# A change to a kernel

A Trainium2 kernel in raw Bass. Each change is traced through the code before it is run; then its result is given, and at the end why.

## The inputs

From the reference program:

~~~python
D_MODEL = 1024
BATCH = 1
SEQ = 512
DEPTH = 2
HEAD_DIM = 64
ROPE_THETA = 10000.0
EPS = 1e-6
NEG_INF = -1e30
Q_BLOCK = 128
MLA_HEADS = 8
MLA_Q_RANK = 256
MLA_KV_RANK = 128
MLA_NOPE_DIM = 64
MLA_ROPE_DIM = 32
MLA_V_DIM = 64
DIL_PATTERNS = ((128, 1), (512, 4), (2048, 16))
DIL_HEADS_PER_GROUP = 4
DIL_HEADS = DIL_HEADS_PER_GROUP * len(DIL_PATTERNS)
BAND_BLOCK = 128
NA_HEADS = 8
NA_KH = 8
NA_KW = 16
GRID_W = 64
N_BRANCH = 3
D_FF = -(-(8 * D_MODEL) // (3 * 256)) * 256
A_COLS = MLA_Q_RANK + MLA_KV_RANK + MLA_ROPE_DIM
B_COLS = 3 * DIL_HEADS * HEAD_DIM
C_COLS = 3 * NA_HEADS * HEAD_DIM
G_COLS = N_BRANCH * D_MODEL
IN_COLS = A_COLS + B_COLS + C_COLS + G_COLS
IN_SPLITS = (MLA_Q_RANK, MLA_Q_RANK + MLA_KV_RANK, A_COLS, A_COLS + B_COLS, A_COLS + B_COLS + C_COLS)
A_OUT = MLA_HEADS * MLA_V_DIM
B_OUT = DIL_HEADS_PER_GROUP * HEAD_DIM
C_OUT = NA_HEADS * HEAD_DIM
N_MIXERS = 2
N_RET = (DEPTH + 1) // 2
N_LRU = DEPTH // 2
RET_HEADS = D_MODEL // 256
def setup_inputs(seed=0):
    out = dict(first_inputs(seed))
    for name, value in second_inputs(seed + 1).items():
        if name != "x":
            out[name + "_2"] = value
    return out
def setup_inputs(seed=0):
    import zlib
    import numpy as np
    out = dict(_drawn_inputs(seed))
    spreads = {}
    factors = {'g_mix': 7.623, 'g_q': 8.0, 'g_kv': 8.0, 'lru_gate_b_2': 23.541, 'g_ffn': 3.283}
    for name, (base, spread) in spreads.items():
        noise = np.random.default_rng([zlib.crc32(name.encode()), seed]).standard_normal(out[name].shape)
        drawn = base * np.exp(spread * noise) if base else spread * noise
        out[name] = __import__('jax').numpy.asarray(drawn.astype(out[name].dtype))
    for name, factor in factors.items():
        out[name] = (out[name] * factor).astype(out[name].dtype)
    return out
~~~

## The kernel

This version passes the check below. Parts that the changes do not touch are left out, as marked.

~~~python
from contextlib import ExitStack
import concourse.bass as bass
import numpy as np
from concourse import mybir
from concourse.alu_op_type import AluOpType as ALU
ACTF = mybir.ActivationFunctionType
AX = mybir.AxisListType
F32 = mybir.dt.float32
F32R = mybir.dt.float32r
S = 512
D = 1024
KT = D // 128
# ... lines 13 to 16 left out
A_COLS = 416
# ... lines 18 to 82 left out
class Due:
    def __init__(self):
        self.events = None
def when(ev):
    if ev is None:
        return 0.0
    if isinstance(ev, Due):
        return None if ev.events is None else when(ev.events)
# ... lines 91 to 94 left out
def need(*events):
    return ("need", list(events))
# ... lines 97 to 104 left out
class Queue:
# ... lines 106 to 108 left out
    def wait(self, *events):
        for ev in events:
            if ev is None:
                continue
            if isinstance(ev, Due):
                assert ev.events is not None, "not queued yet"
                self.wait(ev.events)
                continue
            if isinstance(ev, list):
                self.wait(*ev)
                continue
            counter, value = ev
            if self.waited.get(counter, 0) < value:
                self.items.append((None, counter.sem, value))
                self.waited[counter] = value
                self.ready = max(self.ready, when(ev))
    def do(self, call, *args, sig=None, by=1, **kw):
        self.clock = max(self.clock, self.ready) + cost(call, args)
        if sig is None:
            self.items.append((call, args, kw, None, 0))
            return None
        self.items.append((call, args, kw, sig.sem, by))
        sig.value += by
        sig.times[sig.value] = self.clock + (2.2 if by == 16 else self.late)
        return (sig, sig.value)
    def replay(self, engine):
        for it in self.items:
            if it[0] is None:
                engine.wait_ge(it[1], it[2])
            else:
                call, args, kw, sem, by = it
                ins = call(*args, **kw)
                if sem is not None:
                    ins.then_inc(sem, by)
class Ring:
    def __init__(self, slots, free, cap):
        self.slots, self.free, self.cap, self.held = slots, free, cap, 0
# ... lines 146 to 149 left out
    def take(self):
# ... lines 151 to 153 left out
        return i, self.slots[i], ev
    def give(self, i, *events):
        self.held -= 1
        self.free.append((i, list(events)))
# ... lines 158 to 165 left out
class Program:
    def __init__(self, nc, inp, out, ctx, mem, order, sems):
# ... lines 168 to 171 left out
        self.pe, self.act, self.dve, self.sp = (Queue() for _ in range(4))
        self.pool = Queue(1.0)
        self.T, self.A, self.V, self.G, self.Y = nc.tensor, nc.scalar, nc.vector, nc.gpsimd, nc.sync
# ... lines 175 to 178 left out
    def count(self, name):
        if name not in self.counts:
            self.counts[name] = Count(self.ctx.enter_context(self.nc.semaphore(name)))
        return self.counts[name]
    def f(self, place, *dims):
        return self._view(F32, place, dims)
# ... lines 185 to 207 left out
    def taker(self, start, end):
        at = [start]
        def take(*dims):
            p = self.region(at[0], int(np.prod(dims)))
            at[0] += (p.size + 7) // 8 * 8
            assert at[0] <= end, (at[0], end)
# ... lines 214 to 217 left out
    def mm3(self, out, wh, wl, xh, xl, first, last, sig=None):
        pe, T = self.pe, self.T
        pe.do(T.matmul, out, wh, xh, start=first, stop=False)
        pe.do(T.matmul, out, wh, xl, start=False, stop=False)
        return pe.do(T.matmul, out, wl, xh, start=False, stop=last, sig=sig)
# ... lines 223 to 239 left out
    def w_load(self, upto=None):
        while self.w_loads < min(len(self.w_plan), self.w_prep + (upto or self.NSLOT), self.w_prep + self.NSLOT):
# ... lines 242 to 244 left out
            self.sp.wait(self.w_raw_free[s])
            dst = self.f(self.w_raw[s], *src.shape[1:])
            self.w_loaded.append(self.sp.do(self.Y.dma_start, dst, src, sig=self.w_dma[s], by=16))
# ... lines 248 to 305 left out
    def n_group(self, src, acts, nk, width, tokens, mid=None, per=None):
        slots, done = [], [None] * 4
        per = per or min(nk, 512 // width)
        for k0 in range(0, nk, 2):
# ... lines 310 to 312 left out
            for b in range(4):
                if k0 == 0:
                    slots += yield from self.g_banks(1)
# ... lines 316 to 318 left out
                for k in ks:
                    s, hi, lo = chunks[k]
                    self.pe.wait(acts.ready[k])
                    ev = self.mm3(slots[b][1][:, 0:width], tokens(acts.hi[:, k, :], b), tokens(acts.lo[:, k, :], b),
                                  hi[:, k % per, :], lo[:, k % per, :], k == 0, k == nk - 1,
                                  sig=self.count("pe_gemm") if k == ks[-1] and (k == nk - 1 or b == 3) else None)
                done[b] = ev
# ... lines 326 to 332 left out
        return slots, done
# ... lines 334 to 341 left out
    def setup(self):
# ... lines 343 to 345 left out
        self.XT = f(KT, S)
        self.HH, self.HL = f(KT, S), f(KT, S)
        self.acts_h = Acts(self.r(self.HH, KT, S), self.r(self.HL, KT, S), KT)
# ... lines 349 to 361 left out
        self.e_ident = self.sp.do(self.Y.dma_start, self.c["ident"], self.inp["consts"][:, 0:128],
                                  sig=self.count("ident_dma"), by=16)
        self.e_small = self.sp.do(self.Y.dma_start, self.f(s0, nsmall), self.inp["small"],
                                  sig=self.count("small_dma"), by=16)
        self.one = self.f(f(1), 1)
        self.half_neg = self.f(f(8), 8)
        self.e_one = self.pool.do(self.G.memset, self.one, 1.0, sig=self.count("pool_set"))
        self.e_half = self.pool.do(self.G.memset, self.half_neg, -0.5, sig=self.count("pool_set"))
# ... lines 370 to 390 left out
        self.e_out = []
# ... lines 392 to 400 left out
        self.e_const = self.sp.do(self.Y.dma_start, self.f(c0, nconst)[:, 128:], self.inp["consts"][:, 128:],
                                  sig=self.count("const_dma"), by=16)
# ... lines 403 to 406 left out
    def norm_tile(self, m, g, ev_x, e_g=None):
        A, V, act, dve = self.A, self.V, self.act, self.dve
        x = self.f(self.XT, KT, S)[:, m, :]
# ... lines 410 to 421 left out
    def double_gain(self):
        yield need(self.e_small)
        self.dve.wait(self.e_small)
        return self.dve.do(self.V.tensor_tensor, self.gg, self.c["g_final"], self.c["norm_g"][:, 0:8], ALU.mult,
                           sig=self.count("sp"))
    def norm_tile2(self, m, g1, ev_x):
        out = self.norm_tile(m, self.gg, ev_x, self.e_gg)
        return out + [self.squares(m, self.f(self.XT, KT, S)[:, m, :], ev_x, 1, g1[:, m:m + 1])]
# ... lines 430 to 440 left out
        def add(e_acc):
            yield need(e_sq, e_acc)
            dve.wait(e_sq, e_acc)
            return dve.do(self.V.tensor_tensor, acc, acc, sq, ALU.add, sig=self.count("acc"))
# ... lines 445 to 450 left out
    def norm_stats(self, parts, dst, ms, phases=False, n=0):
        pe, T, dve = self.pe, self.T, self.dve
        width = 8 if phases else 4
        events = [e for _, e in parts]
        yield need(events)
        i, ps = yield from self.t_bank()
        pe.wait(events, self.e_one)
        for b in range(width):
            for x, (a, _) in enumerate(parts):
                st = a[:, 128 * b:128 * b + 128] if b < 4 else a[:, b - 4::4]
                ev = pe.do(T.matmul, ps[:, b:b + 1], st, self.one, start=x == 0, stop=x == len(parts) - 1,
# ... lines 462 to 465 left out
        if n == 0:
            readers, self.r_free = self.r_free, []
            dve.wait(ev, readers)
            e = dve.do(self.V.tensor_scalar, ms[:, 0:width], ps[:, 0:width], 1.0 / D, EPS, ALU.mult, ALU.add,
# ... lines 470 to 472 left out
            e = self.pool.do(self.G.tensor_tensor, dst[:, 0:width], ms[:, 0:width], self.half_neg[:, 0:width],
# ... lines 474 to 478 left out
        e = dve.do(self.V.tensor_scalar, ms, ps[:, 0:4], 1.0 / D, None, ALU.mult, sig=self.count("dve_ms"))
# ... lines 480 to 496 left out
    def norm(self, phases=False):
        self.e_r = self.spawn(self.norm_stats(self.sums[0], self.R, self.ms, phases))
        self.e_rb = self.spawn(self.row_form(self.R, self.e_r, self.RB, self.rb_free))
    def load_x(self, g):
        sp, pe, T = self.sp, self.pe, self.T
        xn = self.f(self.M, 4, D)
        xin = self.inp["x"].rearrange("o (b p) d -> p (o b) d", p=128)
        xt = self.f(self.XT, KT, S)
        loads = []
        for c in range(4):
            loads.append(sp.do(self.Y.dma_start, xn[:, :, 256 * c:256 * c + 256], xin[:, :, 256 * c:256 * c + 256],
                               sig=self.count(f"x_dma{c}"), by=16))
            self.w_load(2 * c + 2)
        def tile(m, turned, ready, before):
# ... lines 511 to 513 left out
            for b in range(4):
                ev = pe.do(T.transpose, ps[:, 128 * b:128 * b + 128], xn[:, b, 128 * m:128 * m + 128], self.ident(),
                           sig=self.count("pe_small") if b == 3 else None)
            turned.events = ev
# ... lines 518 to 522 left out
            ready.events, self.acts_h.ready[m] = used[0], ready
            if m == KT - 1:
                for (_, due), (_, e1) in zip(sums, self.sums[0]):
                    due.events = e1
            return [e, used]
        for m in range(KT):
            turned, self.acts_h.ready[m] = Due(), Due()
            self.x_ready[m] = self.spawn(tile(m, turned, self.acts_h.ready[m], self.acts_h.ready[m - 2] if m > 1 else None))
        self.e_xn = turned
        sums = self.sums[0] = [(self.f(self.ACC, S), Due())]
    def spill_x(self):
        xt = self.f(self.XT, KT, S)
        def chain(m, ready):
            yield need(ready)
            self.sp.wait(ready)
            return self.sp.do(self.Y.dma_start, self.inp["x_scr"][m], xt[:, m, :], sig=self.count("x_spill"), by=16)
        self.e_spill = [self.spawn(chain(m, self.x_ready[m])) for m in range(KT)]
    def reload_x(self, free):
        xt = self.f(self.XT, KT, S)
        def chain(m):
            yield need(self.e_spill, free)
            self.sp.wait(self.e_spill, free)
            return self.sp.do(self.Y.dma_start, xt[:, m, :], self.inp["x_scr"][m], sig=self.count(f"x_load{m}"), by=16)
        self.x_ready = [self.spawn(chain(m)) for m in range(KT)]
    def merge(self, *groups):
# ... lines 548 to 561 left out
        while True:
# ... lines 563 to 566 left out
            if self.picks is None:
                now = self.pe.clock
                at = [(ready(s), n) for n, s in enumerate(live)]
                at = [x for x in at if x[0] is not None]
                assert at, [s[3] for s in live]
                side = min([x for x in at if live[x[1]][0] is None], default=None)
                able = [x for x in at if live[x[1]][0] is not None and x[0] <= now]
                if side and (side[0] <= now or not able and side[0] <= min(at)[0]):
# ... lines 575 to 577 left out
                else:
                    n = min(at)[1]
# ... lines 580 to 603 left out
    def spawn(self, gen):
        due = Due()
        def run():
            due.events = yield from gen
        self.spawned.append(run())
        return due
# ... lines 610 to 631 left out
    def rope_scaled(self):
        dve, V = self.dve, self.V
        yield need(self.e_r, self.e_const, self.rope_free)
        raw_b, raw_a = self.c["rope_b"], self.c["rope_a"]
        dve.wait(self.e_r, self.e_const, self.rope_free)
# ... lines 637 to 644 left out
    def proj_a(self, l):
        pe, act, dve, pool, T, A, V = self.pe, self.act, self.dve, self.pool, self.T, self.A, self.V
# ... lines 647 to 649 left out
        slots, done = yield from self.n_group(self.w_cols(w, 0, A_COLS), self.acts_h, KT, A_COLS,
# ... lines 651 to 657 left out
        def copies():
            for b in range(4):
                i, ps = slots[b]
                yield need(done[b], self.acc_free)
                act.wait(done[b])
# ... lines 663 to 672 left out
        def norms():
            r2 = self.R[:, 0:4].unsqueeze(1).to_broadcast([128, 2, 4])
            v = lambda o: sq[:, o:o + 8].rearrange("p (a b) -> p a b", a=2)
            yield need(e_sq, self.e_r)
            dve.wait(e_sq, self.e_r)
# ... lines 678 to 684 left out
            e = pool.do(self.G.tensor_tensor, sq[:, 8:16], sq[:, 0:8], self.half_neg, ALU.pow, sig=self.count("pool_a"))
# ... lines 686 to 747 left out
    def mla_v(self, l):
# ... lines 749 to 753 left out
        slots, done = yield from self.n_group(src, kv, 1, S,
                                       lambda x, b: x[:, 128 * b:128 * b + 128])
        hi, lo = self.r(self.a_v[0], 4, S), self.r(self.a_v[1], 4, S)
        self.a_v_ready = [self.evac_later(hi[:, b, :], lo[:, b, :], slots[b][1], done[b], give=(self.gb, slots[b][0]))
# ... lines 758 to 760 left out
    def evac(self, hi, lo, src, ev, scale=None, free=None):
        chain = self.evac_chain(hi, lo, src, ev, scale, free)
        while True:
            try:
                next(chain)
            except StopIteration as done:
                return done.value
    def evac_chain(self, hi, lo, src, ev, scale=None, free=None, give=None):
        act, dve, A, V = self.act, self.dve, self.A, self.V
# ... lines 770 to 783 left out
    def mla_q(self, l, g):
        act, dve, A, V = self.act, self.dve, self.A, self.V
        w = self.inp["w_uq"][l]
        yield need(self.acts_c.ready[0:2])
        slots, done = yield from self.n_group(self.w_cols(w, 384 * g, 384), self.acts_c, 2, 384,
# ... lines 789 to 793 left out
        def chain(b, before):
            i, ps = slots[b]
            p4 = ps[:, 0:384].rearrange("p (h c) -> p h c", h=4)
            yield need(done[b], free, before)
            act.wait(done[b], free)
# ... lines 799 to 804 left out
            dve.wait(done[b], e1, free, before)
# ... lines 806 to 848 left out
    def mla_scores(self, l):
        dve, act, V = self.dve, self.act, self.V
        NP = len(self.a_p)
        for u in range(32):
# ... lines 853 to 865 left out
            def chain(i, ps, k, ev, p_free):
                st = self.f(self.a_st, NP, 4)[:, k, :]
# ... lines 868 to 870 left out
                e1 = dve.do(V.tensor_reduce, st[:, 0:1], ps, AX.X, ALU.min, sig=self.count("a_min"))
                yield need(e1)
                act.wait(e1, p_free)
                e2 = act.do(self.A.activation, p, ps, ACTF.Exp, bias=st[:, 0:1], scale=-1.0, accum_out=st[:, 1:2],
# ... lines 875 to 878 left out
                e = dve.do(V.reciprocal, st[:, 2:3], st[:, 1:2], sig=self.count("a_rec"))
                dve.wait(e)
                if self.PS == 0 or self.PS == 3 and k % 2 or self.PS == 4 and k != 0:
                    return dve.do(V.tensor_scalar, p, p, st[:, 2:3], None, ALU.mult, sig=self.count("a_scale"))
                yield need(e)
                if self.PS == 1 or self.PS == 2 and k % 2:
                    self.pool.wait(e)
                    return self.pool.do(self.G.tensor_scalar, p, p, st[:, 2:3], None, ALU.mult, sig=self.count("a_scalep"))
                act.wait(e)
                return act.do(self.A.activation, p, p, ACTF.Copy, scale=st[:, 2:3], sig=self.count("a_scalea"))
# ... lines 889 to 893 left out
    def mla_turn(self, l):
        pe, T = self.pe, self.T
        NP = len(self.a_p)
# ... lines 897 to 913 left out
    def mla_out(self, l):
        for u in range(32):
# ... lines 916 to 924 left out
            for c in range(4):
                ks = slice(128 * c, 128 * c + 128)
# ... lines 927 to 931 left out
            if b == 3:
                rows = slice(64 * (h % 2), 64 * (h % 2) + 64)
# ... lines 934 to 948 left out
    def gate(self, l, which, m, dst, free):
        i, ps, ev = yield from self.product(self.inp["w_in"][l], G0 + D * which + 128 * m, self.acts_h, KT)
# ... lines 951 to 1000 left out
    def band_clear(self, offs, free):
        for o in offs:
            for j in range(5):
                self.pool.wait(free)
                e = self.pool.do(self.G.memset, self.f(o + 320 * j, 64), 0.0, sig=self.count("pool_set"))
        self.e_clear = e
    def band_scores(self, q, k, center, add, p_off, st, free):
        dve, act = self.dve, self.act
        due = []
        def chain(i, ps, ev, windows):
            yield need(ev, free)
            mins = []
            for j, w0, w1, o, p in windows:
                dve.wait(ev, free, self.e_clear)
                e = dve.do(self.V.tensor_tensor_reduce, p, ps[:, o + w0:o + w1], add(j, w0, w1), 1.0, 3e38,
                           ALU.add, ALU.min, st(j, 0), sig=self.count("b_min"))
                mins.append(e)
            self.tb.give(i, e)
            for e, (j, w0, w1, o, p) in zip(mins, windows):
                yield need(e)
                act.wait(e)
                e2 = act.do(self.A.activation, p, p, ACTF.Exp, bias=st(j, 0), scale=-1.0, accum_out=st(j, 1),
# ... lines 1023 to 1043 left out
    def pt_pieces(self, cells):
        pe, T = self.pe, self.T
        pending = []
        def pv(piece, n, e):
            hi, lo = self.r(self.b_pt[n][0], S), self.r(self.b_pt[n][1], S)
            pe.wait(e)
            for x, (p, out, v, first, last, ready) in enumerate(piece):
                sl = slice(128 * x, 128 * x + 128)
# ... lines 1052 to 1090 left out
    def dil_v(self, l, which):
# ... lines 1092 to 1103 left out
        slots, done = yield from self.n_group(src, self.acts_h, KT, 256, tok,
                                       per=2 if which is None else 1)
        def chain(b):
# ... lines 1107 to 1109 left out
            i, ps = slots[b]
            return (yield from self.evac_chain(hi[:, b, :], lo[:, b, :], ps[:, 0:256], done[b],
                                               self.R[:, r0 + b:r0 + b + 1], [before, self.e_r], (self.gb, i)))
# ... lines 1113 to 1122 left out
    def dil_proj(self, l, u, which):
        dve, V = self.dve, self.V
# ... lines 1125 to 1130 left out
        slots, done = yield from self.n_group(lambda k0, n: self.two(w, k0, n, c, 3), self.acts_h, KT, 384, lambda x, b: x[:, 128 * b:128 * b + 128])
        qn = self.f(self.b_n[which], 4, 384)
        free = self.e_qn_free[which]
        def chain(b):
            i, ps = slots[b]
# ... lines 1136 to 1138 left out
            yield need(done[b])
            dve.wait(done[b], self.sq_free[0], self.e_rope)
# ... lines 1141 to 1177 left out
    def dil_head_s(self, l, hh):
        dve, act, sp, V, A = self.dve, self.act, self.sp, self.V, self.A
        n = hh % 2
        rows = slice(64 * (hh % 2), 64 * (hh % 2) + 64)
        st = self.f(self.b_st[n], 2, 4, 3, 2)
# ... lines 1183 to 1186 left out
        due, ev = yield from self.band_scores(
            part(0), part(3), lambda j: j, lambda j, w0, w1: self.c["mask0"][:, w0:w1], self.b_p[n],
            lambda j, x: st[:, 0, j, 0, x:x + 1], free)
        def chain(g, i, ps, ev):
            yield need(ev, free)
            mins = []
            for b in range(4):
                sl = slice(128 * b, 128 * b + 128)
                p = self.f(self.b_p12[n][g - 1], S)[:, sl]
                dve.wait(ev, free)
                e = dve.do(V.tensor_tensor_reduce, p, ps[:, sl], self.c[f"mask{g}"], 1.0, 3e38, ALU.add, ALU.min,
                           st[:, 1, b, g, 0:1], sig=self.count("b_min"))
                mins.append(e)
            self.tb.give(i, e)
            for b in range(4):
# ... lines 1202 to 1204 left out
                e2 = act.do(A.activation, p, p, ACTF.Exp, bias=st[:, 1, b, g, 0:1], scale=-1.0,
                            accum_out=st[:, 1, b, g, 1:2], sig=self.count("b_exp"))
            return [e2, e]
        for g in (1, 2):
# ... lines 1209 to 1212 left out
            for b in range(4):
                sl = slice(128 * b, 128 * b + 128)
# ... lines 1215 to 1219 left out
        before = self.e_st_in[n]
        def exchange():
# ... lines 1222 to 1224 left out
            nat, ph = st[:, 0], st[:, 1]
            yield need(due, before)
            pool.wait(due, before)
            pool.do(self.G.dma_start, s0.rearrange("(b p) c -> p b c", p=128), nat[:, :, 0, :], sig=c1, by=16)
            e = pool.do(self.G.dma_start, s1.rearrange("(p b) c -> p b c", b=4),
                        ph[:, :, 1:3, :].rearrange("p b g c -> p b (g c)"), sig=c1, by=16)
            yield need(e)
            pool.wait(e)
            pool.do(self.G.dma_start, ph[:, :, 0, :], s0.rearrange("(p b) c -> p b c", b=4), sig=c2, by=16)
            return pool.do(self.G.dma_start, nat[:, :, 1:3, :].rearrange("p b g c -> p b (g c)"),
                           s1.rearrange("(b p) c -> p b c", p=128), sig=c2, by=16)
# ... lines 1236 to 1239 left out
    def dil_head_o(self, l, hh):
        dve, act, V, A = self.dve, self.act, self.V, self.A
        n = hh % 2
        s = self.count("b_joint")
        st = self.f(self.b_st[n], 8, 3, 2)
        lo_, hi_ = st[:, :, :, 0], st[:, :, :, 1]
        w = self.f(self.b_w[n], 3, 8, 3)
        w8 = self.f(self.b_w8[n], 2, 8)
        stats, near = self.e_st_in[n], Due()
        self.e_st_rd[n] = Due()
        def joint(rd, before):
# ... lines 1251 to 1262 left out
            rd.events = e
# ... lines 1264 to 1275 left out
            near.events = e
# ... lines 1277 to 1282 left out
        scaled = self.spawn(joint(self.e_st_rd[n], self.e_w_free[n]))
        self.e_w_free[n] = scaled
# ... lines 1285 to 1298 left out
        for x, (j, kb, at) in enumerate(cc):
            first = x == 0 or cc[x - 1][0] != j
            last = x == len(cc) - 1 or cc[x + 1][0] != j
            cells.append((p0[:, at:at + 128], o0[0:64, 128 * j:128 * j + 128],
                          [v[:, kb, 64 * hh:64 * hh + 64] for v in v0], first, last, near))
        for b in range(4):
            for g in (1, 2):
                c = 128 * (g - 1) + 64 * (hh % 2)
                cells.append((self.f(self.b_p12[n][g - 1], S)[:, 128 * b:128 * b + 128],
                              o1[0:64, 128 * b:128 * b + 128], [v[:, b, c:c + 64] for v in v12], g == 1, g == 2,
                              scaled))
# ... lines 1310 to 1316 left out
        rows = slice(64 * (hh % 2), 64 * (hh % 2) + 64)
# ... lines 1318 to 1353 left out
    def nei_project(self, l, hp):
        pe, act, dve, T, A, V = self.pe, self.act, self.dve, self.T, self.A, self.V
# ... lines 1356 to 1364 left out
        for which in range(3):
# ... lines 1366 to 1369 left out
            def chain(which, i, ps, ev, tmp, before, scaled):
# ... lines 1371 to 1378 left out
                scaled.events = e
# ... lines 1380 to 1383 left out
            scaled = Due()
            due = self.spawn(chain(which, i, ps, ev, tmp, self.sq_free[0][k], scaled))
# ... lines 1386 to 1388 left out
            else:
                self.sq_free[0][k] = Due()
                self.v_turns.append((hp, tmp, scaled, self.sq_free[0][k], free))
                self.mark(f"c{l}_v{hp}")
    def nei_turn(self, l, hp, tmp, e, turned, free):
# ... lines 1394 to 1400 left out
        turned.events = ev
# ... lines 1402 to 1406 left out
    def nei_bias(self, l, h):
        n = h % 2
        pool, sp = self.pool, self.sp
# ... lines 1410 to 1412 left out
        def chain():
            yield need(raw_free)
            sp.wait(raw_free, self.e_rpb)
            for half in range(2):
                src = bass.AP(tensor=scr.tensor, offset=scr.offset + 8 * half * 7680 + (8 * l + h) * 480,
                              ap=[[32, 8], [7680, 8], [1, 256]])
                e = sp.do(self.Y.dma_start, raw[64 * half:64 * half + 64, :], src, sig=self.count(f"c_bias{n}"), by=16)
# ... lines 1420 to 1424 left out
            for t in range(3):
                m = mask[:, t].unsqueeze(2).to_broadcast([128, 4, 8, 8])
                e = pool.do(self.G.tensor_tensor, bm[:, t], m, rv, ALU.subtract, sig=self.count("c_bm"))
            return e
        self.c_raw_free[n] = self.e_bm[n] = self.spawn(chain())
    def nei_head_s(self, l, h):
        n = h % 2
        base = self.c_kv[(h // 2) % 3]
        rows = slice(64 * (h % 2), 64 * (h % 2) + 64)
        part = lambda o: [self.r(base + o + S * x, S)[rows, :] for x in range(2)]
        st = self.f(self.b_st[n], 3, 4)
# ... lines 1436 to 1439 left out
        due, ev = yield from self.band_scores(part(0), part(1024), lambda j: 3 - j,
                                              lambda j, w0, w1: bm[:, kind(j), w0:w1], self.b_p[n],
                                              lambda j, x: st[:, x, j:j + 1],
# ... lines 1443 to 1446 left out
    def nei_scale(self, l, h):
        dve, V = self.dve, self.V
        n = h % 2
        s = self.count("b_joint")
        st = self.f(self.b_st[n], 3, 4)
        due = self.e_cexp[n]
        def chain():
            yield need(due)
            dve.wait(due)
            e = dve.do(V.reciprocal, st[:, 2, :], st[:, 1, :], sig=s)
            dve.wait(e)
            for j in range(4):
                w0, w1 = (64, 256) if j == 3 else (0, 192) if j == 0 else (0, 256)
                p = self.f(self.b_p[n], self.P_LEN)[:, 64 + 320 * j + w0:64 + 320 * j + w1]
                e = dve.do(V.tensor_scalar, p, p, st[:, 2, j:j + 1], None, ALU.mult, sig=s)
            return e
        self.e_w_free[n] = self.spawn(chain())
    def nei_head_o(self, l, h):
# ... lines 1465 to 1474 left out
        for x, (j, kb, at) in enumerate(cc):
# ... lines 1476 to 1478 left out
            cells.append((p0[:, at:at + 128], o[0:64, 128 * j:128 * j + 128], [y[:, kb, c:c + 64] for y in v],
# ... lines 1480 to 1488 left out
        rows = slice(64 * (h % 2), 64 * (h % 2) + 64)
# ... lines 1490 to 1513 left out
    def load_rpb(self):
# ... lines 1515 to 1517 left out
        self.e_rpb = self.pool.do(self.G.dma_start, dst, src, sig=self.count("rpb_dma"), by=16)
    def product(self, w, c0, acts, nk):
        [(i, ps)] = yield from self.g_banks(1)
        st = {}
        src = self.w_cols(w, c0)
        for k in range(0, nk, 4):
            ks = range(k, min(nk, k + 4))
            yield need([acts.ready[x] for x in ks])
            ev = self.t_group(src, acts, nk, ps, ks, st)
# ... lines 1527 to 1542 left out
        for n, (which, m) in enumerate(jobs):
# ... lines 1544 to 1559 left out
    def residual(self, w, nk, acts, factor, norm, first=()):
        first = list(first)
        def chain(m, i, ps, ev, before):
            x = self.f(self.XT, KT, S)[:, m, :]
# ... lines 1564 to 1594 left out
    def ffn_hidden(self, wg, cg, wu, cu):
        dve, act, V, A = self.dve, self.act, self.V, self.A
# ... lines 1597 to 1630 left out
        for m in range(n):
            for x in range(2):
                if first:
                    got = first.pop(0)
                else:
                    [(i, ps)] = yield from self.g_banks(1)
                    st = {}
                    for k in (0, 4):
                        ev = self.t_group(srcs[2 * m + x], self.acts_h, KT, ps, range(k, k + 4), st)
# ... lines 1640 to 1648 left out
    def layer1(self, l, norm_next):
        self.spill_x()
        self.e_gate = {}
        self.y1 = Acts(self.r(self.XT, 4, S), self.r(self.XT + 4 * S, 4, S), 4)
# ... lines 1653 to 1699 left out
        def rest():
# ... lines 1701 to 1704 left out
        self.merge((1, [rest()]))
        self.f_free = self.acts_done
    def norm2(self):
        dve, V, pool, G = self.dve, self.V, self.pool, self.G
# ... lines 1709 to 1711 left out
        def both():
# ... lines 1713 to 1721 left out
            e = pool.do(G.tensor_tensor, self.R[:, 0:4], ms, self.half_neg[:, 0:4], ALU.pow, sig=self.count("pool_r"))
            yield need(e)
            dve.wait(e)
            return dve.do(V.tensor_tensor, self.R[:, 0:4], self.R[:, 0:4], self.R1, ALU.mult, sig=s)
        self.e_r = self.spawn(both())
        self.e_rb = self.spawn(self.row_form(self.R, self.e_r, self.RB, self.rb_free))
        self.e_rb1 = self.spawn(self.row_form(self.R1, self.e_r, self.f(self.RB1, S), []))
    def sandwich(self, src, evs, g_post, g_next):
        dve, act, pool, V, A = self.dve, self.act, self.pool, self.V, self.A
        self.norm()
        e_rb = self.e_rb
        xt = self.f(self.XT, KT, S)
        acc = self.f(self.ACC, S)
        sums = []
        def tile(m, before):
            t, x = src[m], xt[:, m, :]
            yield need(e_rb, evs[m], before, halves[m - 2] if m >= 2 and g_next is not None else None)
            dve.wait(e_rb, evs[m])
            e = dve.do(V.tensor_tensor, t, t, self.RB, ALU.mult, sig=self.count("post"))
            self.rb_free.append(e)
            dve.wait(e, before)
            return dve.do(V.scalar_tensor_tensor, x, t, g_post[:, m:m + 1], x, ALU.mult, ALU.add,
                          sig=self.count("post"))
        def parts(m, e, free):
            t, x = src[m], xt[:, m, :]
            gc = g_next[:, m:m + 1]
            hi, lo = self.acts_h.hi[:, m, :], self.acts_h.lo[:, m, :]
            yield need(e, free)
            act.wait(e, free)
            e_hi = halves[m].events = act.do(A.activation, hi, x, ACTF.Copy, scale=gc, sig=self.count("h_hi"))
            squared[m].events = act.do(A.activation, t, x, ACTF.Square, sig=self.count("sq"))
            yield need(e_hi)
            dve.wait(e_hi, free)
            e_lo = dve.do(V.scalar_tensor_tensor, lo, x, gc, hi.bitcast(F32), ALU.mult, ALU.subtract,
                          sig=self.count("h_lo"))
            return [e_hi, e_lo]
        def add(a, b, before):
            yield need(before, self.acc_free[0])
            pool.wait(before, self.acc_free[0])
            return pool.do(self.G.tensor_tensor, acc, a, b, ALU.add, sig=self.count("acc"))
        squared, halves = [Due() for _ in range(KT)], [Due() for _ in range(KT)]
        for m in range(KT):
            e = self.spawn(tile(m, self.x_ready[m]))
            if g_next is None:
                self.spawn(self.store_tile(m, xt[:, m, :], e))
                continue
            self.acts_h.ready[m] = self.spawn(parts(m, e, self.h_free))
            self.x_ready[m] = [e, self.acts_h.ready[m], squared[m]]
        if g_next is None:
            return
        e = self.spawn(add(src[0], src[1], [squared[0], squared[1]]))
        for m in range(2, KT):
            e = self.spawn(add(acc, src[m], [e, squared[m]]))
        self.sums[0] = [(acc, e)]
        self.src_free = self.x_ready + [e]
    def turn_x(self):
        pe, T, act = self.pe, self.T, self.act
        xt = self.f(self.XT, KT, S)
        dst = self.inp["xn_scr"].rearrange("(b p) (m d) -> p m b d", p=128, d=128)
        def tile(m, e, before):
            yield need(e, before)
            i, ps = yield from self.t_bank()
            pe.wait(e)
            for b in range(4):
                ev = pe.do(T.transpose, ps[:, 128 * b:128 * b + 128], xt[:, m, 128 * b:128 * b + 128], self.ident(),
                           sig=self.count("pe_small") if b == 3 else None)
            o = self.f(self.region(self.MIX + (2 * (FF // 128) + 6 + m % 2) * S, S), S)
            yield need(ev)
            act.wait(ev, before)
            e = act.do(self.A.activation, o, ps, ACTF.Copy, sig=self.count("store"))
            self.tb.give(i, e)
            yield need(e)
            self.sp.wait(e)
            return self.sp.do(self.Y.dma_start, dst[:, m], o.rearrange("p (b d) -> p b d", b=4),
                              sig=self.count(f"xn_out{m % 2}"), by=16)
        due = []
        for m in range(KT):
            due.append(self.spawn(tile(m, self.x_ready[m], due[m - 2] if m > 1 else self.f_free)))
        self.e_turned = due
    def last_out(self, w):
        dve, act, pool, sp, V, A, G = self.dve, self.act, self.pool, self.sp, self.V, self.A, self.G
# ... lines 1803 to 1810 stand in the diff
            sp.wait(h_free, turned)
            src = self.inp["xn_scr"].rearrange("(b p) d -> p b d", p=128)
            e = sp.do(self.Y.dma_start, xn, src, sig=self.count("xn_in"), by=16)
            g = self.inp["g_last"]
# ... lines 1815 to 1822 stand in the diff
                sq = self.f(self.SQ[f], S)
                yield need(done[b, f], self.sq_free[0][f])
                act.wait(done[b, f], self.sq_free[0][f])
                e = act.do(A.activation, sq, slots[b, f][1], ACTF.Square, accum_out=st[:, f:f + 1],
                           sig=self.count("sq"))
                self.sq_free[0][f] = e
            yield need(e)
            dve.wait(e)
            e = dve.do(V.tensor_tensor, st[:, 0:1], st[:, 0:1], st[:, 1:2], ALU.add, sig=s)
            dve.wait(e)
            e = dve.do(V.tensor_scalar, st[:, 0:1], st[:, 0:1], 1.0 / D, EPS, ALU.mult, ALU.add, sig=s)
# ... lines 1834 to 1853 stand in the diff
            for f in range(2):
                for k in ks:
                    if (k, f) not in held:
                        held[k, f] = self.w_take(w[128 * k:128 * k + 128, S * f:S * f + S], S)
                    s, hi, lo = held[k, f]
                    for b in blocks:
                        if k == 0:
                            slots[b, f] = (yield from self.g_banks(1))[0]
                        yield need(acts.ready[k])
                        self.pe.wait(acts.ready[k])
                        at = slice(128 * b, 128 * b + 128)
                        ev = self.mm3(slots[b, f][1], acts.hi[:, k, at], acts.lo[:, k, at], hi, lo, k == 0,
                                      k == nk - 1, sig=self.count("pe_gemm") if k == nk - 1 or b == 3 else None)
                        done[b, f] = ev
                        yield
# ... lines 1869 to 1875 stand in the diff
        self.r_cs = [cs, cs + S]
        self.r_d = [take(S), take(S)]
        self.r_qk = take(4, 2, S)
        self.r_v = [take(4, S), take(4, S)]
        self.r_z = take(4, S)
        self.r_p = [take(1280), take(1280)]
        self.r_y = [take(4, S), take(4, S)]
        self.r_m = take(KT, S)
        self.r_o = take(S)
        self.r_t = take(2, S)
        self.r_st = take(4, 6)
        self.r_mv = take(4, 2)
        self.r_c = take(24)
    def ret_rope(self, x, pair, free):
        dve, V = self.dve, self.V
        cs, sn = self.f(self.r_cs[0], S), self.f(self.r_cs[1], S)
        t = self.f(self.r_t, 2, S)
        s = self.count("rope")
        def chain(half, before):
            a, b = (cs, sn) if half == 0 else (sn, cs)
            yield need(pair[0][2], pair[1][2], before, self.e_cs)
            dve.wait(pair[0][2], pair[1][2], self.e_cs, before)
            dve.do(V.tensor_tensor, t[:, 0], pair[0][1], a, ALU.mult, sig=s)
            e = dve.do(V.tensor_tensor, t[:, 1], pair[1][1], b, ALU.mult, sig=s)
            if half:
                for p in pair:
                    self.gb.give(p[0], e)
            dve.wait(e)
            e = dve.do(V.tensor_tensor, t[:, 0], t[:, 0], t[:, 1], ALU.subtract if half == 0 else ALU.add, sig=s)
            n = 2 * x + half
            return (yield from self.evac_chain(self.r(self.r_qk + 2 * n * S, S), self.r(self.r_qk + (2 * n + 1) * S, S),
                                               t[:, 0], e, free=free))
        for half in range(2):
            self.e_t["r"] = self.e_rqk[2 * x + half] = self.spawn(chain(half, self.e_t["r"]))
    def ret_qk(self, h, first=None):
        w = self.inp["ret_w_in"][0]
        got = list(first or [])
        for x in range(2):
            for half in range(2):
                if len(got) > 2 * x + half:
                    continue
                i, ps, ev = yield from self.product(w, 1024 * x + 256 * h + 128 * half, self.acts_h, KT)
                got.append((i, ps, ev))
            if x == 0 and h:
                yield f"r_s{h - 1}"
            self.ret_rope(x, got[2 * x:2 * x + 2], self.e_rs)
        self.mark(f"r_qk{h}")
    def ret_v(self, h):
        w = self.inp["ret_w_in"][0]
        slots, done = yield from self.n_group(self.w_cols(w, 2048 + 512 * h, 512), self.acts_h, KT, 512, lambda x, b: x[:, 128 * b:128 * b + 128])
        hi, lo = self.r(self.r_v[0], 4, S), self.r(self.r_v[1], 4, S)
        def chain(b):
            if h:
                yield f"r_o{h - 1}"
            i, ps = slots[b]
            return (yield from self.evac_chain(hi[:, b, :], lo[:, b, :], ps, done[b], self.R[:, b:b + 1],
                                               [self.e_ro, self.e_r], (self.gb, i)))
        self.e_rv = [self.spawn(chain(b)) for b in range(4)]
        self.r_free += self.e_rv
        self.mark(f"r_v{h}")
    def ret_g(self, h):
        act, dve = self.act, self.dve
        w = self.inp["ret_w_in"][0]
        slots, done = yield from self.n_group(self.w_cols(w, 4096 + 512 * h, 512), self.acts_h, KT, 512, lambda x, b: x[:, 128 * b:128 * b + 128])
        z = self.f(self.r_z, 4, S)
        def chain(b):
            if h:
                yield f"r_n{h - 1}"
            i, ps = slots[b]
            yield need(done[b], self.e_zfree, self.e_rh)
            act.wait(done[b], self.e_zfree, self.e_rh)
            e = act.do(self.A.activation, z[:, b, :], ps, ACTF.Tanh, scale=self.r_half[:, b:b + 1],
                       sig=self.count("r_tanh"))
            yield need(e)
            dve.wait(e)
            e = dve.do(self.V.scalar_tensor_tensor, z[:, b, :], z[:, b, :], 1.0, ps, ALU.add, ALU.mult,
                       sig=self.count("r_z"))
            self.gb.give(i, e)
            return e
        self.e_rz = [self.spawn(chain(b)) for b in range(4)]
        self.mark(f"r_g{h}")
    def ret_attend(self, h):
        pe, act, dve, pool, T, A, V = self.pe, self.act, self.dve, self.pool, self.T, self.A, self.V
# ... lines 1959 to 1968 left out
        at = [0, 512, 896, 1152]
# ... lines 1970 to 1972 left out
        def weigh(lb, i, ps, ev, before, ro, dec):
# ... lines 1974 to 1978 left out
            return (yield from self.evac_chain(ph[:, at[lb]:at[lb] + n], pl[:, at[lb]:at[lb] + n], t[:, 0:n], e,
# ... lines 1980 to 1995 left out
        st, mv = self.f(self.r_st, 4, 6), self.f(self.r_mv, 4, 2)
        c = self.f(self.r_c, 24)
        banks, stats = [], []
        def moments(nb, ps, ev):
            yield need(ev)
            dve.wait(ev)
            e = dve.do(V.bn_stats, st[:, nb, :], ps, sig=self.count("r_bn"))
            dve.wait(e)
            return dve.do(V.bn_aggr, mv[:, nb, :], st[:, nb, :], sig=self.count("r_bn"))
        for nb in range(4):
            yield need(e_p[:nb + 1], self.e_rv[:nb + 1])
            i, ps = yield from self.t_bank()
            for lb in range(nb + 1):
                pe.wait(e_p[lb], self.e_rv[lb])
                a = at[lb] + 128 * (nb - lb)
# ... lines 2011 to 2018 left out
        def normed(to):
# ... lines 2020 to 2024 left out
            e = pool.do(self.G.tensor_tensor, c[:, 4:8], c[:, 0:4], self.half_neg[:, 0:4], ALU.pow,
# ... lines 2026 to 2057 left out
    def ret_decay(self, h):
        self.sp.wait(self.e_dfree[h % 2])
        self.e_dec[h % 2] = self.sp.do(self.Y.dma_start, self.f(self.r_d[h % 2], S), self.inp["decay"][h],
                                       sig=self.count(f"r_dec{h % 2}"), by=16)
# ... lines 2062 to 2081 left out
    def retention(self):
        dve, act, V = self.dve, self.act, self.V
# ... lines 2084 to 2088 left out
        self.sp.wait(ff)
        cst = self.f(self.r_cs[0], 2, S)
        e_cs = self.sp.do(self.Y.dma_start, cst, self.inp["ret_rope"], sig=self.count("r_rope"), by=16)
# ... lines 2092 to 2100 left out
        def half():
            yield need(self.e_r, ff)
            dve.wait(self.e_r, ff)
# ... lines 2104 to 2112 left out
        def dense():
# ... lines 2114 to 2116 left out
            xt = self.f(self.XT, KT, S)
# ... lines 2118 to 2142 left out
    def softplus(self):
        dve, act, V, A = self.dve, self.act, self.V, self.A
        a, o = self.c["a_param"], self.sp_place
        e_, s_, p_, q_, sp, spn = (self.f(o + 12 * n, 12) for n in range(6))
        s = self.count("sp")
# ... lines 2148 to 2187 left out
        dve.do(V.tensor_scalar, sp, q_, 4.0, None, ALU.mult, sig=s)
        e = dve.do(V.tensor_scalar, spn, q_, -4.0, None, ALU.mult, sig=s)
        self.sp4, self.sp4n = sp, spn
# ... lines 2191 to 2283 left out
    def lru_scan(self, n):
        act, dve, V, A = self.act, self.dve, self.V, self.A
        s = self.count("l_scan")
        T = [self.f(o, S) for o in self.l_t]
# ... lines 2288 to 2321 left out
        def states(x):
# ... lines 2323 to 2343 left out
            self.acts_l.ready[m].events = [e1, e2]
# ... lines 2345 to 2349 left out
    def lru(self):
        pool = self.pool
        self.acts_l = Acts(self.r(self.l_y[0], 12, S), self.r(self.l_y[1], 12, S), 12)
        self.acts_l.ready = [Due() for _ in range(12)]
# ... lines 2354 to 2357 left out
        def zero():
            yield need(ff)
            pool.wait(ff)
            for x in range(2):
                e = pool.do(self.G.memset, self.f(self.l_raw[x], 4), 0.0, sig=self.count("pool_set"))
# ... lines 2363 to 2426 left out
    def everything(self):
# ... lines 2428 to 2444 left out
        self.sp.wait(self.e_spill, self.e_out, self.e_rpb)
def _build(nc, inp, out, final):
    ctx = ExitStack()
    with ctx:
# ... lines 2449 to 2458 left out
        with nc.Block() as block:
            @block.sync
            def _(e):
                p.sp.replay(e)
            @block.tensor
            def _(e):
                p.pe.replay(e)
            @block.scalar
            def _(e):
                p.act.replay(e)
            @block.vector
            def _(e):
                p.dve.replay(e)
            @block.gpsimd
# ... lines 2473 to 2483 left out
_SCRATCH = {"x_scr": (8, 128, 512), "st_scr": (4, 512, 2), "st_scr2": (4, 512, 4), "rpb_scr": (16, 240, 32),
            "xn_scr": (S, D)}
def kernel(**inputs):
# ... lines 2487 to 2509 left out
    out = nc.dram_tensor("out_0_dram", (1, S, D), F32, kind="ExternalOutput").ap()
# ... lines 2511 to 2513 left out
~~~

## The check

Each version is built for the chip and then run in the instruction-level simulator with its race detector on. The run must end, and the outputs must be finite and agree with the reference within bounds. A version can fail by a data race, a semaphore race, a deadlock, NaN or inf, wrong values, a read of memory that it has not written, or a refusal by the build. The simulator fills memory that was never written with NaN and refuses most reads of bytes that still belong to an earlier tile.

## Change 1, to the kernel above

~~~diff
--- before.py
+++ after.py
@@ -1803,8 +1803,7 @@
         acts, nk = self.acts_f, FF // 128
         self.gb.cap = 8
         xn = self.f(self.HH, 4, D)
-        rest = self.f(self.HL, 4, D)
-        gain, o = rest[:, 0], [rest[:, 1], rest[:, 2]]
+        gain, o = self.f(self.HL, 4, D)[:, 0], self.f(self.XT, 4, D)
         h_free, turned = self.h_free, self.e_turned
         def loads():
             yield need(h_free, turned)
@@ -1815,8 +1814,9 @@
             src = bass.AP(tensor=g.tensor, offset=g.offset, ap=[[0, 128], [1, D]])
             return [e, sp.do(self.Y.dma_start, gain, src, sig=self.count("g_in"), by=16)]
         loaded = self.spawn(loads())
-        slots, done, outs = {}, {}, []
-        def block(b, out_free):
+        slots, done = {}, {}
+        scaled = {(b, f): Due() for b in range(4) for f in range(2)}
+        def block(b):
             st = self.f(self.l_st, 4, 4)[:, b]
             s = self.count("last")
             for f in range(2):
@@ -1834,20 +1834,26 @@
             pool.wait(e, self.e_half)
             e_r = pool.do(G.tensor_tensor, st[:, 2:3], st[:, 0:1], self.half_neg[:, 0:1], ALU.pow,
                           sig=self.count("pool_r"))
-            yield need(e_r, loaded, out_free)
             for f in range(2):
                 at = slice(S * f, S * f + S)
-                dve.wait(e_r, loaded, out_free)
-                e = dve.do(V.scalar_tensor_tensor, o[b % 2][:, at], slots[b, f][1], st[:, 2:3], gain[:, at], ALU.mult,
+                yield need(e_r, loaded, turned)
+                dve.wait(e_r, loaded, turned)
+                e = dve.do(V.scalar_tensor_tensor, o[:, b, at], slots[b, f][1], st[:, 2:3], gain[:, at], ALU.mult,
                            ALU.mult, sig=s)
                 self.gb.give(slots[b, f][0], e)
-                dve.wait(e)
-                e = dve.do(V.tensor_tensor, o[b % 2][:, at], o[b % 2][:, at], xn[:, b, at], ALU.add, sig=s)
-                sp.wait(e)
-                out = sp.do(self.Y.dma_start, self.out[0, 128 * b:128 * b + 128, at], o[b % 2][:, at],
-                            sig=self.count(f"out{b}"), by=16)
-            self.e_out.append(out)
-            return out
+                scaled[b, f].events = e
+            self.e_out.append(self.spawn(add(b, 0, pool, G)))
+            self.e_out.append(self.spawn(add(b, 1, dve, V)))
+        def add(b, f, queue, engine):
+            at = slice(S * f, S * f + S)
+            yield need(scaled[b, f])
+            queue.wait(scaled[b, f], loaded)
+            e = queue.do(engine.tensor_tensor, o[:, b, at], o[:, b, at], xn[:, b, at], ALU.add,
+                         sig=self.count(f"last_add{f}"))
+            yield need(e)
+            sp.wait(e)
+            return sp.do(self.Y.dma_start, self.out[0, 128 * b:128 * b + 128, at], o[:, b, at],
+                         sig=self.count(f"out{f}"), by=16)
         parts = [([k], range(4)) for k in range(nk - 2)] + [([nk - 2, nk - 1], [b]) for b in range(4)]
         held = {}
         for ks, blocks in parts:
@@ -1869,7 +1875,7 @@
                     if b == 3:
                         self.w_give(s, ev)
             if len(blocks) == 1:
-                outs.append(self.spawn(block(b, outs[b - 2] if b > 1 else None)))
+                self.spawn(block(b))
     def ret_setup(self):
         take = self.taker(self.MIX, self.ACC2.start)
         cs = take(2, S)
~~~

### Trace

1. The diff by hunk.
 - Hunk 1: `o` moves from two rows of `HL` to `self.f(self.XT, 4, D)`. `gain` stays `HL` row 0.
 - Hunk 2: `outs` is dropped, `scaled` is a table of eight `Due`s, and `block` loses `out_free`.
 - Hunk 3: the scale writes `o[:, b, at]` after `e_r, loaded, turned`. The add of `xn` goes to a spawned `add`, on Pool for f=0 and DVE for f=1, with semaphores `last_add0/1`. The output DMA counts on `out{f}` instead of `out{b}`.
 - Hunk 4: `self.spawn(block(b))` drops the dependence on block b-2.

2. Shape of the new buffer. `XT` is taken as `f(KT, S)`, 8 x 512 = 4096 floats per partition. `f(self.XT, 4, D)` is 4 x 1024 = 4096. Block 0 uses 0..1023 and block 3 uses 3072..4095, so the view fits exactly. `gain` and `xn` keep their earlier bytes in `HL` and `HH`, and no SBUF is added.

3. Who still reads `XT` when DVE first writes it? In the printed code the readers are the transposes in `turn_x` and, in `sandwich`, the ACT copy to `hi`, the ACT Square and the DVE subtract for `lo`.
 - A tile of `turn_x` does `pe.wait(e)` with `e = self.x_ready[m]`. `sandwich` sets `self.x_ready[m] = [e, self.acts_h.ready[m], squared[m]]`, so that wait covers the `hi`, `lo` and Square reads.
 - The transpose signals `ev` at b == 3, ACT waits `ev` and writes the staging region, and SP waits ACT before its DMA. PE matmuls complete in program order, so the b == 3 signal covers all four transposes.
 - `turned` lists all eight of those DMAs, and DVE executes `dve.wait(e_r, loaded, turned)` before each scale.
 Block 0 writes columns spanning tiles m=0 and m=1, while block 3 spans m=6 and m=7. Since every tile is in `turned`, the different row layout does not matter. The call order of `sandwich` and `turn_x` is left out; the lists printed chain that way if the last sandwich precedes the turn.

4. Could a later writer of `XT` collide? `reload_x` writes it by DMA, but its completions are in `x_ready`, which the sandwich tile waits on. The final residual does not return to `XT` in the printed part: `last_out` takes x from `xn_scr` into `HH`. Parts of `ffn_hidden` are left out, so a temporary there cannot be checked.

5. The removed `out_free`. It kept block b from overwriting `o[b % 2]` while block b-2's output DMA read it. Now blocks 0, 1, 2, 3 have rows 0, 1, 2, 3 of `o`, each written once by the scale and once by its own add. No row is reused, so the removed wait has nothing left to guard.

6. Trace of b=0. DVE scales f=0 from PSUM `slots[0, 0][1]`, gives the bank back with event `e`, and sets `scaled[0, 0].events = e`. It then does f=1 the same way. Both adds are spawned after that.
 - `add(0, 0, pool, G)`: Pool waits `scaled[0, 0]` and `loaded`, then reads `o` and `xn`. All operands are in SBUF, so Pool's lack of PSUM access is no obstacle. Its read of DVE's bytes is behind DVE's completion.
 - `add(0, 1, dve, V)`: DVE reads what DVE has just written. The Trainium skill's Vector page says the pipeline drain does not make a same-engine read-after-write safe; here `queue.wait(scaled[b, f], loaded)` supplies the semaphore.
 - SP waits the add's event before its DMA. The halves 0..511 and 512..1023 are disjoint in SBUF and in the output.
 For b=2 and b=3 only the row changes. The bank is returned after the scale, its last reader, because the add does not touch PSUM.

7. Semaphores of the adds. `last_add0` is incremented only by Pool and `last_add1` only by DVE, each reaching 4. SP waits the value of its own add. `last` still has DVE alone as incrementer. There is no mixed writer.

8. `out0` and `out1`: is sharing one counter among four output DMAs a semaphore race? Before, `out{b}` collected two DMAs and was waited at 32. Now `out0` reaches 64, and the final `self.sp.wait(self.e_spill, self.e_out, self.e_rpb)` walks the entries and emits thresholds such as 16, 32, 48, 64 for both counters. The DMA page warns that a partial threshold can be met by increments of a later DMA in flight.
 Does a threshold below 64 release anything? All of these waits sit one after another at the tail, and no instruction between them touches the buffers. Only 64 has to mean completion, and 4 x 16 = 64 is reached only when all four have landed. A detector that objected to the intermediate thresholds would also object to the eight `x_spill` DMAs on one counter, waited in list order by `reload_x` on the same SP queue; that form is in code that builds and runs clean. The risk that remains is small.

9. Build order and deadlock. `add` is defined before any `block` generator runs. `need(scaled[b, f])` is already satisfied when spawned, and `loaded` is queued because the scale waited on it. Every wait names an event already queued, so the replayed streams cannot form a cycle: Pool's add for block 0 depends only on earlier DVE work and the loads.
 Spawning from inside a spawned chain is new in the printed part. If `merge` stopped before the last adds, the final wait would hit `assert ev.events is not None`. The collecting lines of `merge` are left out, so this cannot be settled.

10. Arithmetic. The value is still slot x r x gain, then plus `xn`, in fp32, in the same order. Pool performing the f=0 add gives the same sum well inside the bounds. All eight halves are stored, b 0..3 by f 0..1.

11. Weighing. No certain fault appears. The riskiest new access is DVE's write into `XT`; it is closed by `dve.wait(e_r, loaded, turned)`, since `turned` includes the sandwich readers through `x_ready`. The residual doubts are the shared `out{f}` thresholds and the unseen collection of nested spawns. The forecast is a pass.

Verdict before the run: it passes the check (chance of passing: 84 in 100).

### Result

The version failed with a semaphore race.

~~~text
SemaphoreRace: SP (I-3669) waits for semaphore $206 out0 >= 16, which can be met by SP (I-3652) (incremented it to 16) and also by SP (I-3664) (incremented it to 64): on hardware the wait may pass after either.
~~~

## Trying a fix

SP's I-3669 waits for `out0` >= 16. I-3652 is counted to 16, but I-3664, counted to 64, can also supply it. With `sig=self.count(f"out{f}")`, each counter takes four DMAs, 4 x 16 = 64, and both `self.e_out.append(self.spawn(add(...)))` lines send partial thresholds to the final `self.sp.wait`. Nothing orders I-3664's increment after that wait or after I-3652's increments. Step 8 saw these thresholds but wrongly argued that the later 64 excuses them; `out1` has the same slip. Each DMA needs a completion count that no other DMA can meet. Restoring `out{b}` alone might not do: both halves are now recorded, so 16 and 32 would share one counter. A counter per `b` and `f` serves wherever the adds queue their DMAs.

~~~diff
--- before.py
+++ after.py
@@ -1854,5 +1854,5 @@
             sp.wait(e)
             return sp.do(self.Y.dma_start, self.out[0, 128 * b:128 * b + 128, at], o[:, b, at],
-                         sig=self.count(f"out{f}"), by=16)
+                         sig=self.count(f"out{b}_{f}"), by=16)
         parts = [([k], range(4)) for k in range(nk - 2)] + [([nk - 2, nk - 1], [b]) for b in range(4)]
         held = {}
~~~

Each of the eight output DMAs now raises its own semaphore to exactly 16, and the final wait asks 16 of each, so no other DMA can satisfy it. Eight counters replace two, six more; with `out0` numbered 206, the 256 hardware semaphores likely leave room. The buffers and the adds' waits stay as traced. A data race hidden behind this message remains possible but looks unlikely. Chance of passing: 88 in 100.

The patched version passed the check.

The pass confirms that one counter per output DMA ends the report, and that the nested spawns and the writes into `XT` build and run clean; the patched version was not run on a chip. The patch removes the ambiguous waits without adding order: the tail still waits for all eight DMAs, and the Pool/DVE split of the adds stays. It gives up the two shared counters for six more semaphores. The failing version, too, ended only after the tail had seen 64 on both counters, so the patch changes nothing that the outputs depend on: it only quiets the check. The try's sentence that each DMA needs a completion count that no other DMA can meet is too strict: by the rule on uncounted increments, a single wait for 64 on each shared counter would also have done (not run).

## Why change 1 failed

The check's "a semaphore race" decides the case: the increment of a DMA that may still be in flight and that a wait does not count must be ordered after that wait or after the increments it does count. Before the change, each `out{b}` held two DMAs, but `self.e_out.append(out)` and `out_free` used only the later event, so every wait on that counter was at its total of 32.

A chip would likely be unharmed (not run): nothing printed between the tail's waits uses the data, and 64 = 4 x 16 still means that all four landed.

The trace in hindsight. Step 8 reached the place, wrote out the thresholds and cited the warning on partial ones, then closed it with "Only 64 has to mean completion". That answers whether a consumer is released early. The check asks something else: whether an uncounted, unordered increment can meet a wait, whatever follows it. It lists a semaphore race apart from a data race.

The step also leaned on `x_spill`: "that form is in code that builds and runs clean". A passing use elsewhere does not clear a new one. The printed lines do not show why those eight DMAs drew no report, so the analogy settles nothing. The better comparison was in the diff: the old code appended only the last event per counter.

Step 9's doubt about nested spawns did not come about: the failing version already built with them, and the patched version keeps them and passes. Step 3's list of readers leaves out the `scalar_tensor_tensor` in the tile of `sandwich`, which reads `x` as well as writing it; its event `e` is in `x_ready`, so the step's conclusion about `turned` stands. Step 5, on the removed `out_free`, holds.

To carry over. When a wait asks for less than the total of a counter, check that each increment it does not count is ordered after the wait or after the increments it counts. DMAs on one counter that are in flight together, all issued before the wait, are ordered after neither, and the race detector may report the wait even when a later wait for the total makes it harmless.
